# A change to a kernel

A Trainium2 kernel in Tile for eight cores. Each change is traced through the code before it is run; then its result is given, and at the end why.

## The inputs

From the reference program:

~~~python
D_MODEL = 1024
BATCH = 1
SEQ = 512
DEPTH = 2
GRID_W = 64
GLA_HEADS = 4
GLA_DK = 64
GLA_DV = 128
GLA_RANK = 16
GLA_TAU = 16.0
GLA_CHUNK = 64
NA_HEADS = 8
NA_DH = 64
WIN_H = 8
WIN_W = 16
Q_BLOCK_W = 16
K_BLOCK_W = 32
N_EXPERTS = 32
N_GROUPS = 4
EXPERTS_PER_GROUP = N_EXPERTS // N_GROUPS
TOP_K = 2
D_EXPERT = 512
MOE_BLOCK = 128
GLA_QK_W = GLA_HEADS * GLA_DK
GLA_V_W = GLA_HEADS * GLA_DV
NA_W = NA_HEADS * NA_DH
MIX_W = GLA_V_W + NA_W
IN_W = 2 * GLA_QK_W + 2 * GLA_V_W + 2 * GLA_RANK + 3 * NA_W
EPS = 1e-6
NEG = -1e30
kernel_name = "hybrid_gla_natten_grouped_moe_encoder"
_drawn_inputs = setup_float32
def setup_float32(seed: int = 0) -> dict:
    key = jax.random.key(0)
    ks = jax.random.split(key, 20)
    nrm = lambda k, s: jax.random.normal(k, s, jnp.float32)
    D = D_MODEL
    return {
        "x": nrm(ks[0], (BATCH, SEQ, D)),
        "c": nrm(ks[1], (BATCH, D)),
        "w_ada": nrm(ks[2], (DEPTH, D, 6 * D)) * (0.5 * D ** -0.5),
        "b_ada": nrm(ks[3], (DEPTH, 6 * D)) * 0.02,
        "attn_norm": 1.0 + 0.05 * nrm(ks[4], (DEPTH, D)),
        "ffn_norm": 1.0 + 0.05 * nrm(ks[5], (DEPTH, D)),
        "w_in": nrm(ks[6], (DEPTH, D, IN_W)) * D ** -0.5,
        "gla_gate_w": nrm(ks[7], (DEPTH, 2, GLA_RANK, GLA_QK_W)) * GLA_RANK ** -0.5,
        "gla_gate_b": 0.1 * nrm(ks[8], (DEPTH, 2, GLA_QK_W)),
        "gla_out_norm": 1.0 + 0.05 * nrm(ks[9], (DEPTH, GLA_DV)),
        "na_q_norm": 1.0 + 0.05 * nrm(ks[10], (DEPTH, NA_DH)),
        "na_k_norm": 1.0 + 0.05 * nrm(ks[11], (DEPTH, NA_DH)),
        "na_rpb": 0.02 * nrm(ks[12], (DEPTH, NA_HEADS, 2 * WIN_H - 1, 2 * WIN_W - 1)),
        "w_out": nrm(ks[13], (DEPTH, MIX_W, D)) * MIX_W ** -0.5,
        "router_w": nrm(ks[14], (D, N_EXPERTS)) * D ** -0.5,
        "router_b": 0.01 * nrm(ks[15], (N_EXPERTS,)),
        "w1": nrm(ks[16], (DEPTH, N_EXPERTS, D, D_EXPERT)) * D ** -0.5,
        "w3": nrm(ks[17], (DEPTH, N_EXPERTS, D, D_EXPERT)) * D ** -0.5,
        "w2": nrm(ks[18], (DEPTH, N_EXPERTS, D_EXPERT, D)) * D_EXPERT ** -0.5,
    }
def setup_float32(seed=0):
    import zlib
    import numpy as np
    out = dict(_drawn_inputs(seed))
    spreads = {}
    factors = {'na_q_norm': 8.0, 'na_k_norm': 4.388, 'na_rpb': 8.0}
    for name, (base, spread) in spreads.items():
        noise = np.random.default_rng([zlib.crc32(name.encode()), seed]).standard_normal(out[name].shape)
        drawn = base * np.exp(spread * noise) if base else spread * noise
        out[name] = __import__('jax').numpy.asarray(drawn.astype(out[name].dtype))
    for name, factor in factors.items():
        out[name] = (out[name] * factor).astype(out[name].dtype)
    return out
def setup_inputs():
    return {k: jnp.asarray(v).astype(jnp.bfloat16) for k, v in setup_float32(0).items()}
~~~

## The kernel

This version passes the check below. Parts that the changes do not touch are left out, as marked.

~~~python
import numpy as np
import ml_dtypes
import concourse.bass as bass
from concourse import mybir
F32 = mybir.dt.float32
BF = mybir.dt.bfloat16
U16 = mybir.dt.uint16
FP = mybir.dt.float16
ACTF = mybir.ActivationFunctionType
ALU = mybir.AluOpType
AX = mybir.AxisListType
RG = [list(range(8))]
C = 64
I32 = mybir.dt.int32
EPS = 1e-6
NEG = -1e30
BLK = [0, 8, 24, 32]
def input_shard_spec():
    eight = ("core_a", "core_b", "hbm")
    return {
        "gla_gate_w": (None, None, None, ("core_a", "core_b")),
        "gla_gate_b": (None, None, ("core_a", "core_b")),
        "na_rpb": (None, eight, None, None),
        "w1": (None, eight, None, None),
        "w3": (None, eight, None, None),
        "w2": (None, eight, None, None),
    }
# ... lines 28 to 39 left out
    same = (a // 64) == (b // 64)
# ... lines 41 to 53 left out
        mm = np.where(ok, 0.0, NEG)
# ... lines 55 to 65 left out
DUMP = None
def kernel(tc, ins, outs):
# ... lines 68 to 72 left out
    with st:
        EN = mybir.EngineType
        st.enter_context(tc.manual_schedule(engines={EN.PE, EN.Activation, EN.DVE, EN.SP, EN.Pool}))
# ... lines 76 to 78 left out
        sb = st.enter_context(tc.sbuf_pool(name="sb", bufs=1))
        ps = st.enter_context(tc.psum_pool(name="ps", bufs=7))
        pw = st.enter_context(tc.psum_pool(name="pw", bufs=1))
        def T(shape, dt=F32, tag=None, bufs=None, name=None):
            return sb.tile(list(shape), dt, tag=tag or name, name=name or tag, bufs=bufs)
        def PS(name="b", dt=F32):
            return ps.tile([128, 512 if dt == F32 else 1024], dt, tag="b", name=name)
        def dump(nm, ap):
            if DUMP is not None and nm in DUMP:
                dd = nc.dram_tensor("d_" + nm, list(ap.shape), ap.dtype)
                sp.dma_start(out=dd[tuple(slice(None) for _ in ap.shape)], in_=ap)
        def mm(out, lhsT, rhs, start, stop, **kw):
            return pe.matmul(out, lhsT, rhs, start=start, stop=stop, skip_group_check=True, **kw)
        wmz = T([128, 512], BF, name="wmz")
        dve.memset(wmz[:], 0.0)
        wps = pw.tile([128, 512], F32, name="wps")
        def warm(n):
            for _ in range(n):
                mm(wps[:], wmz[:, 0:128], wmz[:], True, True)
# ... lines 98 to 101 left out
        bcol = T([128, 96], F32, name="bcol")
        def CC(k):
            return cst[:, coff[k][0]:coff[k][1]]
        ident, ones = CC("ident"), CC("ones")
        def gate(dma, on):
            tc.add_manual_dep(dma.ins, on.ins.name, mybir.DependencyInfo(mybir.DependencyClass.Sync, mybir.DependencyReason.DATA), reason="load order")
        pend = []
        def ld(out, in_):
            d = sp.dma_start(out=out, in_=in_)
            while pend:
                gate(d, pend.pop())
            return d
        def after(inst):
            pend[:] = [inst]
        zt = T([16, 64], BF, name="zt")
        pool.memset(zt[:], 0.0)
        rpb = [nc.dram_tensor(f"rpbpad{l}", [16, 64], BF) for l in range(2)]
# ... lines 119 to 121 left out
        def load_wada(l, part):
            n, off = ((256, 0), (512, 2048))[part]
            w = T([128, 8, n], BF, tag=f"wada{part}")
            src = ins["w_ada"][l].rearrange("(p k) c -> p k c", p=128)
            for h in range(2 + 2 * part):
                q = 4 - 2 * part
                ld(w[:, q * h:q * h + q], src[:, q * h:q * h + q, bass.ds(pid * n + off, n)])
            return w
# ... lines 130 to 142 left out
        def load_win_b(l, w):
            src = ins["w_in"][l].rearrange("(k p) c -> p k c", p=128)
            hg = (pid // 2) * 64
            w["fm"] = T([128, 8, 4, 128], BF, tag="wfm")
            ld(w["fm"][:, :, 2, 0:64], src[:, :, bass.ds(pid * 64 + 1568, 64)])
            ld(w["fm"][:, :, 2, 64:128], src[:, :, bass.ds(pid * 64 + 2080, 64)])
            ld(w["fm"][:, :, 3, 0:64], src[:, :, bass.ds(pid * 64 + 1024, 64)])
            ld(w["fm"][:, :, 3, 64:128], src[:, :, bass.ds(pid * 64 + 2592, 64)])
            ld(w["zv"][:, :, 128:192], src[:, :, bass.ds(pid * 64 + 512, 64)])
            ld(w["zv"][:, :, 192:256], src[:, :, bass.ds(hg + 256, 64)])
            ld(w["fm"][:, :, 0, 0:64], src[:, :, bass.ds(hg, 64)])
        def dup_win(w):
            for h in range(2):
                pool.tensor_copy(w["fm"][:, :, 1, 64 * h:64 * h + 64], w["zv"][:, :, 192:256])
            pool.tensor_copy(w["fm"][:, :, 0, 64:128], w["fm"][:, :, 0, 0:64])
        def load_wout(l):
            big = T([128, 4, 4, 1024], BF, tag="w2b", name="wout")
            w = big[:, 0:2].rearrange("p a k c -> p (a k) c")
            for h in range(2):
                src = ins["w_out"][l, h * 512:(h + 1) * 512].rearrange("(s p) c -> p s c", p=64)
                for g in range(4):
                    ld(w[h * 64:h * 64 + 64, 2 * g:2 * g + 2], src[:, 2 * g:2 * g + 2])
            return w
        def load_mats(l, ws, *which):
            for e, i in which:
                nm = ("w1", "w3", "w2")[i]
                n = (8, 8, 4)[i]
                if nm not in ws:
                    ws[nm] = T([128, 4, n, 4096 // n], BF, tag=nm + "b", name=nm)
                src = ins[nm][l, e].rearrange("(k p) c -> p k c", p=128)
                for h in range(4):
                    q = n // 4
                    ld(ws[nm][:, e, q * h:q * h + q], src[:, q * h:q * h + q])
# ... lines 176 to 192 left out
        def bcast(out, in_, **kw):
            with tc.collective(replica_groups=RG, shared_outs=[out], sems=1) as cc:
                (r,) = cc.sems
                inc = cc.remote_dma_broadcast_einops(out, in_, remote_sem=r, **kw)
                cc.wait_inc(r, inc, acquire=[out])
# ... lines 198 to 224 left out
        def hp_group(k2):
            hp = PS("hp", FP)
            for k in (2 * k2, 2 * k2 + 1):
                for t in range(4):
                    o = (k % 2) * 512 + t * 128
                    pe.transpose(hp[:, o:o + 128], xn[:, t, k * 128:(k + 1) * 128], idh[:])
                hps.append(hp[:, (k % 2) * 512:(k % 2) * 512 + 512])
        def mod_send(m):
            bcast(m[1][:], m[0][:], repeat="R p j -> S p R j")
        def mod_mv(l, w, part, go=True):
            n = (2, 4)[part]
            mp = PS("mp")
# ... lines 237 to 245 left out
            return mod, i_
        def mod_post(l, part, mod):
            n = (2, 4)[part]
            mv = mod[:].rearrange("p r j -> p (r j)")
            o = 48 * l + 16 * part
            dve.tensor_tensor(mv, mv, bcol[:, o:o + 8 * n], ALU.add)
            return mv
        def mod_a(l, mod):
            mv = mod_post(l, 0, mod)
            s1 = T([128, 8], F32, tag="s1", bufs=2)
            dve.scalar_tensor_tensor(s1[:], mv[:, 8:16], 1.0, vcol[:, 8 * l:8 * l + 8], ALU.add, ALU.mult)
            return dict(sh1=mv[:, 0:8], s1=s1)
        def mod_b(l, mod, d):
            mv = mod_post(l, 1, mod)
            d.update(g1=mv[:, 0:8], sh2=mv[:, 8:16], sc2=mv[:, 16:24], g2=mv[:, 24:32])
        def mod_c(l, d):
            s2 = T([128, 8], F32, tag="s2", bufs=2)
            dve.scalar_tensor_tensor(s2[:], d["sc2"], 1.0, vcol[:, 16 + 8 * l:24 + 8 * l], ALU.add, ALU.mult)
            wr = T([128, 8, 32], F32, tag="wr", bufs=2)
            pool.tensor_tensor(wr[:], rw32[:], s2[:].unsqueeze(2).to_broadcast([128, 8, 32]), ALU.mult)
            cp = PS("cp")
            for k in range(8):
                mm(cp[0:64, 0:32], d["sh2"][:, k:k + 1].to_broadcast([128, 64]), rw32[:, k, :], k == 0, k == 7)
            cvec = T([64, 32], F32, tag="cvec", bufs=2)
            dve.tensor_copy(cvec[:], cp[0:64, 0:32])
            d["s2"], d["wr"], d["cvec"] = s2, wr, cvec
# ... lines 272 to 343 left out
        def gap0():
            warm(3)
            mod_b(0, md["b0"], mod0)
            xp = PS("xp", BF)
            for k in range(8):
                pe.transpose(xp[:, k * 64:(k + 1) * 64], xo_tok[:, k * 128:(k + 1) * 128], ident[0:64, 0:64])
            act.copy(xT0[:], xp[:, 0:512].rearrange("p (k t) -> p k t", k=8))
            rbp = PS("rbp")
            mm(rbp[0:64, 0:32], ones[0:1, 0:64], rbrow[:], True, True)
            dve.tensor_copy(rbb[:], rbp[0:64, 0:32])
            mod_c(0, mod0)
            warm(1)
        def mid0():
            md["b0"], _ = mod_mv(0, wadab0, 1)
        def gap1():
            warm(3)
            mod_b(1, md["b1"][1], mod1)
            mod_c(1, mod1)
            warm(4)
        def mixer(l, hT, w, bt, gap, hook, mid, hook2):
            def fm(i):
                o = PS("fm")
                for k in ((0, 2, 1, 3, 4, 5, 7, 6) if l == 0 and i == 2 else range(8)):
                    rhs = hT[:, k, :]
                    if i >= 2:
                        rhs = rhs.rearrange("p (r b c) -> p b r c", r=8, b=8)
                    mm(o[:], w["fm"][:, k, i, :], rhs, k == 0, k == (6 if l == 0 and i == 2 else 7))
                return o
# ... lines 372 to 381 left out
            mm(msp[:], CC("bd64"), sq[:], True, True)
            za = T([128, 512], F32, tag="f2", bufs=8, name="za")
            zh = [z[:].rearrange("p (t c) -> p t c", t=2)[:, :, 0:128] for z in zv]
            vh = [z[:].rearrange("p (t c) -> p t c", t=2)[:, :, 128:256].rearrange("p t (a c) -> p t a c", a=2) for z in zv]
# ... lines 386 to 390 left out
            for h in range(2):
                dve.scalar_tensor_tensor(la[:, 2 * h:2 * h + 2], zh[h], 0.0,
                                         za[:, 256 * h:256 * h + 256].rearrange("p (t c) -> p t c", t=2), ALU.min, ALU.subtract)
            rsn = T([128, 512], F32, tag="f2", bufs=8, name="rsn")
            rsqrt(nc, act, rsn[:], msp[:], 1.0, EPS)
            qp = fm(0)
            qT = T([64, 512], FP, tag="h1", bufs=10, name="qT")
            kT = T([64, 512], FP, tag="h1", bufs=10, name="kT")
            dve.scalar_tensor_tensor(qT[:], nap[0:64, :], vcol[0:64, 32 + l:33 + l], rsn[0:64, :], ALU.mult, ALU.mult)
            dve.scalar_tensor_tensor(kT[:], nap[64:128, :], vcol[64:128, 32 + l:33 + l], rsn[64:128, :], ALU.mult, ALU.mult)
            bfm = PS("bfm")
            ekp = PS("ekp")
            ekv = ekp[:].rearrange("p (t c) -> p t c", t=4)
            mm(ekv[:, :, 0:64], CC("ef"), la[:, :, 0:64], True, True)
            mm(ekv[:, :, 64:128], CC("eb"), la[:, :, 64:128], True, True)
            scp = PS("scp")
            for c in range(4):
                mm(bfm[0:64, c * 128:(c + 1) * 128], la[:, c, 0:64], CC("trif"), True, True)
                mm(scp[0:64, 2 * c:2 * c + 2], la[:, c, 0:64], CC("scf"), True, True)
            for c in range(4):
                mm(bfm[64:128, c * 128:(c + 1) * 128], la[:, c, 64:128], CC("trib"), True, True)
                mm(scp[64:128, 2 * (3 - c):2 * (3 - c) + 2], la[:, c, 64:128], CC("scb"), True, True)
            ek = T([128, 4, 2, 64], BF, tag="h1", bufs=10, name="ek")
            act.activation(ek[:], ekp[:].rearrange("p (t a c) -> p t a c", t=4, a=2), ACTF.Exp)
# ... lines 415 to 417 left out
            for h in range(2):
                act.copy(vk[:, 2 * h:2 * h + 2], vh[h])
            ea = T([128, 512], F32, tag="f2", bufs=8, name="ea")
            eb = T([128, 512], F32, tag="f2", bufs=8, name="eb")
            act.activation(ea[:], bfm[:], ACTF.Exp)
            act.activation(eb[:], bfm[:], ACTF.Exp, scale=-1.0)
            kh = T([128, 4, 2, 64], BF, tag="h1", bufs=10, name="kh")
            dve.tensor_tensor(kh[:], ek[:], vk[:, :, 1:2, :].to_broadcast([128, 4, 2, 64]), ALU.mult)
            nmax = T([128, 4], F32, tag="nmax")
            nsum = T([128, 4], F32, tag="nsum")
            P = T([128, 4, 256], FP, tag="f2", bufs=8, name="Pna")
            nas = []
            for h in range(2):
                sp_ = PS("nas")
                nas.append(sp_)
                for j in range(2):
                    n = 2 * h + j
                    mm(sp_[:, j * 256:(j + 1) * 256], CC("anti"), bt[:, [0, 1, 1, 2][n]], j == 0, False)
                for j in range(2):
                    n = 2 * h + j
                    mm(sp_[:, j * 256:(j + 1) * 256], qT[:, n * 128:(n + 1) * 128], kT[:, BLK[n] * 8:BLK[n] * 8 + 256], False, True)
            up = PS("up")
            upv = up[:, 0:256].rearrange("p (s c) -> p s c", s=4)
            for c in range(4):
                mm(upv[0:64, c, :], kh[:, c, 0, :], vk[:, c, 0, :], True, True)
                mm(upv[64:128, 3 - c, :], kh[:, c, 1, :], vk[:, c, 0, :], True, True)
            qd = T([128, 512], BF, tag="h1", bufs=10, name="qd")
            kd = T([128, 512], BF, tag="h1", bufs=10, name="kd")
            dve.scalar_tensor_tensor(qd[:], ea[:], 1e30, qp[:], ALU.min, ALU.mult)
            for h in range(2):
                dve.tensor_reduce(nmax[:, 2 * h:2 * h + 2], nas[h][:].rearrange("p (j k) -> p j k", j=2), AX.X, ALU.max, negate=True)
                for j in range(2):
                    n = 2 * h + j
                    act.activation(P[:, n], nas[h][:, j * 256:(j + 1) * 256], ACTF.Exp, bias=nmax[:, n:n + 1], accum_out=nsum[:, n:n + 1])
            U = T([128, 3, 64], F32, tag="U")
            act.copy(U[:], upv[:, 0:3, :])
            kp = fm(1)
            mid()
            dve.scalar_tensor_tensor(kd[:], eb[:], 1e30, kp[:], ALU.min, ALU.mult)
            dve.reciprocal(nsum[:], nsum[:])
            for n in range(4):
                dve.tensor_scalar(P[:, n], P[:, n], nsum[:, n:n + 1], None, ALU.mult)
            dve.scalar_tensor_tensor(U[:, 1], U[:, 0], sce[:, 1, 0:1], U[:, 1], ALU.mult, ALU.add)
            dve.scalar_tensor_tensor(U[:, 2], U[:, 1], sce[:, 2, 0:1], U[:, 2], ALU.mult, ALU.add)
            for s_ in range(1, 4):
                dve.tensor_scalar(Sc[0:64, s_, :], U[0:64, s_ - 1, :], sce[0:64, s_, 1:2], None, ALU.mult)
# ... lines 464 to 466 left out
            for c in range(4):
                cs = slice(c * 128, (c + 1) * 128)
                mm(sfp[:, cs], kd[0:64, cs], qd[0:64, cs], True, True)
                mm(sbp[:, cs], kd[64:128, cs], qd[64:128, cs], True, True)
            ggp = fm(3)
            ptp = PS("ptp", FP)
            for i in range(8):
                pe.transpose(ptp[:, i * 128:(i + 1) * 128], P[:, i // 2, 128 * (i % 2):128 * (i % 2) + 128], idh[:])
            sT = T([128, 4, 128], BF, tag="h1", bufs=10, name="sT")
            act.copy(sT[:], sfp[:].rearrange("p (c i) -> p c i", c=4))
            dve.copy_predicated(sT[:], CC("mkb").bitcast(U16).unsqueeze(1).to_broadcast([128, 4, 128]), sbp[:].rearrange("p (c i) -> p c i", c=4))
            vT = T([128, 512], FP, tag="h1", bufs=10, name="vT")
            act.copy(vT[64:128, :], ggp[64:128, :])
            ge = T([64, 512], F32, tag="f2", bufs=8, name="ge")
            act.activation(ge[:], ggp[0:64, :], ACTF.Exp, scale=-1.0)
            act.activation(ge[:], ge[:], ACTF.Ln, bias=1.0)
            act.activation(ge[:], ge[:], ACTF.Exp, scale=-1.0)
            vnp = PS("vnp", FP)
            for i in range(7):
                pe.transpose(vnp[:, i * 64:(i + 1) * 64], vT[64:128, i * 64:i * 64 + 128], idh[64:128, 64:128])
            PT = T([128, 8, 128], FP, tag="f2", bufs=8, name="PTna")
            pv = ptp[:].rearrange("p (i q) -> p i q", i=8)
            dve.tensor_copy(PT[:], pv[:])
            vn = T([128, 7, 64], FP, tag="h1", bufs=10, name="vn")
            dve.tensor_copy(vn[:], vnp[:, 0:448].rearrange("p (i c) -> p i c", i=7))
            on = PS("on")
            og = PS("og")
            for c in range(4):
                cs = slice(c * 128, (c + 1) * 128)
                mm(og[0:64, cs], vk[:, c, 0, :], sT[:, c, :], True, False)
                mm(og[0:64, cs], Sc[:, c, :], qd[:, cs], False, True)
            for n in range(4):
                for h in range(2):
                    mm(on[64:128, n * 128:(n + 1) * 128], vn[:, BLK[n] // 8 + 2 * h, :], PT[:, 2 * n + h, :], h == 0, h == 1)
            dve.tensor_tensor(send[0:64, :, 64:128].rearrange("p r (b c) -> p b r c", b=8), ggp[0:64, :].rearrange("p (b r c) -> p b r c", b=8, r=8),
                              ge[:].rearrange("p (b r c) -> p b r c", b=8, r=8), ALU.mult)
            act.copy(send[0:64, :, 0:64], og[0:64, :].rearrange("p (r t) -> p r t", r=8))
            onv = on[64:128, :].rearrange("p (b r c) -> p b r c", b=8, r=8)
            sdv = send[64:128, :, 0:64].rearrange("p r (b c) -> p b r c", b=8)
            i_s = act.copy(sdv, onv)
            hook2(i_s)
            recv = T([128, 8, 128], BF, tag="f2", bufs=8, name="recv")
            bcast(recv[:], send[:], rearrange="R p S f -> S p R f")
            gap()
            return recv
        def attn_out(l, recv, xT, mod, wout):
            rv = recv[0:64].rearrange("p (h a) f -> p h a f", a=2)
            sqr = T([64, 4, 2, 64], BF, tag="h1", bufs=10, name="sqr")
            act.activation(sqr[:], rv[:, :, :, 0:64], ACTF.Square)
            for a in range(2):
                dve.scalar_tensor_tensor(rv[:, :, a, 64:128], rv[:, :, a, 64:128], vcol[0:64, 34 + 2 * l + a:35 + 2 * l + a],
                                         rv[:, :, a, 0:64], ALU.mult, ALU.mult)
            sp4 = PS("sp4")
            for a in range(2):
# ... lines 521 to 523 left out
            for h in range(2):
                dve.tensor_tensor(rv[:, 2 * h:2 * h + 2, :, 0:64], rv[:, 2 * h:2 * h + 2, :, 64:128], s4[:, 2 * h:2 * h + 2].unsqueeze(2).to_broadcast([64, 2, 2, 64]), ALU.mult)
            x1 = T([128, 8, 64], F32, tag="xT", bufs=2)
            sq = T([128, 8, 64], BF, tag="h1", bufs=10, name="sqo")
            ops = [PS("wo"), PS("wo")]
            for g, h in ((0, 0), (0, 1), (1, 0), (1, 1)):
# ... lines 530 to 532 left out
                if g == 1:
                    for m in range(4):
                        k = 4 * h + m
                        dve.scalar_tensor_tensor(x1[:, k], ops[h][:, m * 64:(m + 1) * 64], mod["g1"][:, k:k + 1], xT[:, k], ALU.mult, ALU.add)
                    hs = slice(4 * h, 4 * h + 4)
                    act.activation(sq[:, hs], x1[:, hs], ACTF.Square)
# ... lines 539 to 556 left out
        def moe(l, x1, sq1, mod, ws, last, hook, mida, midb, mide, late, lasth):
# ... lines 558 to 560 left out
            for h in range(2):
                for k in range(4 * h, 4 * h + 4):
                    mm(lp[0:64, 0:32], x1[:, k, :], mod["wr"][:, k, :], k == 0, k == 7)
                for k in range(4 * h, 4 * h + 4):
                    mm(p2[0:64, 0:1], sq1[:, k, :], ones[:, 0:1], k == 0, k == 7)
# ... lines 566 to 571 left out
            act.activation(r[:, 0:64], r[:, 0:64], ACTF.Exp, scale=-0.5)
            t = T([128, 8, 64], F32, tag="f2", bufs=8, name="wot")
            bc = lambda ap, a, b: ap[:, a:b].unsqueeze(2).to_broadcast([128, b - a, 64])
            rb = lambda a, b: r[:, 0:64].unsqueeze(1).to_broadcast([128, b - a, 64])
            pool.tensor_tensor(t[:, 5:8], x1[:, 5:8], bc(mod["s2"], 5, 8), ALU.mult)
            lg = T([64, 32], F32, tag="lg")
            dve.scalar_tensor_tensor(lg[:], lp[0:64, 0:32], r[0:64, 64:65], mod["cvec"][:], ALU.mult, ALU.add)
            act.activation(lg[:], lg[:], ACTF.Exp, scale=-1.0)
            h2 = T([128, 8, 64], FP, tag="h1", bufs=10, name="h2own")
            dve.tensor_tensor(t[:, 0:5], x1[:, 0:5], rb(0, 5), ALU.mult)
            for k in (3, 4):
                act.activation(h2[:, k], t[:, k], ACTF.Identity, bias=mod["sh2"][:, k:k + 1], scale=mod["s2"][:, k:k + 1])
            dve.tensor_tensor(t[:, 0:3], t[:, 0:3], bc(mod["s2"], 0, 3), ALU.mult)
            dve.tensor_tensor(h2[:, 0:3], t[:, 0:3], bc(mod["sh2"], 0, 3), ALU.add)
            pool.tensor_tensor(t[:, 5:8], t[:, 5:8], rb(5, 8), ALU.mult)
            pool.tensor_tensor(h2[:, 5:8], t[:, 5:8], bc(mod["sh2"], 5, 8), ALU.add)
            g4 = lambda ap: ap.rearrange("p (g e) -> p g e", g=4)
            dve.tensor_scalar(lg[:], lg[:], 1.0, None, ALU.add)
            dve.reciprocal(lg[:], lg[:])
            sel = T([64, 4, 8], F32, tag="sel")
            dve.tensor_tensor(sel[:], g4(lg[:]), g4(rbb[:]), ALU.add)
            m8 = T([64, 4, 8], F32, tag="m8")
            for g in range(4):
                dve.max(m8[:, g], sel[:, g])
            gs = T([64, 4], F32, tag="gs")
            gm = T([64, 1], F32, tag="gm")
            dve.tensor_tensor(gs[:], m8[:, :, 0], m8[:, :, 1], ALU.add)
            dve.tensor_reduce(gm[:], gs[:], AX.X, ALU.max)
            dve.tensor_scalar(gs[:], gs[:], gm[:], 1e30, ALU.is_lt, ALU.mult)
            dve.tensor_tensor(gs[:], gs[:], m8[:, :, 1], ALU.add)
            mk = T([64, 4, 8], F32, tag="mk")
            dve.tensor_tensor(mk[:], sel[:], gs[:].unsqueeze(2).to_broadcast([64, 4, 8]), ALU.is_ge)
            gsum = T([64, 1], F32, tag="gsum")
            dve.scalar_tensor_tensor(mk[:], mk[:], 1.0, g4(lg[:]), ALU.mult, ALU.mult, accum_out=gsum[:])
            dve.reciprocal(gsum[:], gsum[:])
            G = T([128, 32], BF, tag="G")
            for h in range(2):
                i_g = dve.tensor_scalar(G[64 * h:64 * h + 64], mk[:].rearrange("p g e -> p (g e)"), gsum[:], None, ALU.mult)
            dump(f"G{l}", G[:])
            Gr = T([128, 8, 4], BF, tag="Gr")
            tp = PS("tkp", FP)
            for k in range(8):
                h, j = k // 4, k % 4
                pe.transpose(tp[64 * h:64 * h + 64, j * 128:(j + 1) * 128], h2[:, k, :], idh[:])
            ht = T([128, 512], FP, tag="h1", bufs=10, name="htok")
            act.copy(ht[:], tp[:, 0:512])
            h2a = T([128, 8, 512], FP, tag="g8", bufs=4, name="h2all")
            with tc.collective(replica_groups=RG, shared_outs=[Gr[:], h2a[:]], sems=3) as cc:
                ra, rb, rc = cc.sems
                ib = cc.remote_dma_broadcast_einops(h2a[:, :, 0:256], ht[:, 0:256], remote_sem=rb, repeat="R p f -> S p R f")
                ia = cc.remote_dma_broadcast_einops(Gr[:], G[:], remote_sem=ra, rearrange="R p (S e) -> S p R e")
                ic = cc.remote_dma_broadcast_einops(h2a[:, :, 256:512], ht[:, 256:512], remote_sem=rc, repeat="R p f -> S p R f")
                cc.wait_inc(ra, ia, acquire=[Gr[:]])
                cc.wait_inc(rb, ib, acquire=[h2a[:, :, 0:256]])
                cc.wait_inc(rc, ic, acquire=[h2a[:, :, 256:512]])
            mida()
            msk = T([128, 32], BF, tag="msk")
            hook(i_g)
            dve.tensor_scalar(msk[:], Gr[:].rearrange("p r e -> p (r e)"), 0.0, None, ALU.is_gt)
            rk = PS("rk")
            mm(rk[:, 0:32], CC("btri"), msk[:], True, False)
            for d in range(1, 8):
                mm(rk[:, 4 * d:32], CC("bones"), msk[:, 0:32 - 4 * d], False, d == 7)
            for R in range(8):
                mm(rk[:, 64:68], CC("bones"), msk[:, 4 * R:4 * R + 4], False, R == 7)
            r1 = T([128, 32, 2], BF, tag="r1")
            dve.scalar_tensor_tensor(r1[:], rk[:, 0:32].unsqueeze(2).to_broadcast([128, 32, 2]), 1.0,
                                     msk[:].unsqueeze(2).to_broadcast([128, 32, 2]), ALU.add, ALU.mult)
            P = T([128, 8, 4, C], BF, tag="g8", bufs=4, name="P")
            iov = CC("iota").rearrange("p (c b) -> p c b", b=2).unsqueeze(1)
            def onehot(q):
                pq = P[:, 2 * q:2 * q + 2].rearrange("p r e (c b) -> p (r e) c b", b=2)
                dve.tensor_tensor(pq, iov[:, :, 0:C // 2].to_broadcast([128, 8, C // 2, 2]),
                                  r1[:, 8 * q:8 * q + 8, :].unsqueeze(2).to_broadcast([128, 8, C // 2, 2]), ALU.is_equal)
            onehot(0)
            cnt = T([128, 4], F32, tag="cnt")
            cmx = T([128, 1], F32, tag="cmx")
            hot = T([128, 4], F32, tag="hot")
            hix = T([128, 1], F32, tag="hix")
            hii = T([128, 1], I32, tag="hii")
            r4 = T([128, 8, 2], BF, tag="r4")
            r4e = T([128, 8, 2, 4], BF, tag="r4e")
            g4 = T([64, 8], BF, tag="g4")
            g4e = T([64, 8, 4], BF, tag="g4e")
            hbc = hot[:].unsqueeze(1)
            dve.scalar_tensor_tensor(cnt[:], CC("i04"), 0.125, rk[:, 64:68], ALU.mult, ALU.add)
            onehot(1)
            dve.tensor_reduce(cmx[:], cnt[:], AX.X, ALU.max)
            onehot(2)
            dve.tensor_scalar(hot[:], cnt[:], cmx[:], None, ALU.is_ge)
            onehot(3)
            dve.tensor_tensor(r4e[:], r1[:].rearrange("p (r e) b -> p r b e", e=4), hbc.unsqueeze(1).to_broadcast([128, 8, 2, 4]), ALU.mult)
            dve.tensor_reduce(r4[:], r4e[:], AX.X, ALU.add)
            P4 = T([128, 8, C], BF, tag="h1", bufs=10, name="P4")
            dve.tensor_tensor(P4[:].rearrange("p r (c b) -> p r c b", b=2), iov[:, :, C // 2:C].to_broadcast([128, 8, C // 2, 2]),
                              r4[:].unsqueeze(2).to_broadcast([128, 8, C // 2, 2]), ALU.is_equal)
            dve.scalar_tensor_tensor(cnt[:], hot[:], 1.0, CC("i04"), ALU.mult, ALU.mult, accum_out=hix[:])
            dve.tensor_copy(hii[:], hix[:])
            midb()
            PG = T([64, 32, C], BF, tag="g8", bufs=4, name="PG")
            PG4 = T([64, 8, C], BF, tag="h1", bufs=10, name="PG4")
            pool.tensor_tensor(PG[:], P[0:64].rearrange("p r e c -> p (r e) c"),
                               Gr[0:64].rearrange("p r e -> p (r e)").unsqueeze(2).to_broadcast([64, 32, C]), ALU.mult)
            pool.tensor_tensor(g4e[:], Gr[0:64], hot[0:64].unsqueeze(1).to_broadcast([64, 8, 4]), ALU.mult)
            PT = T([128, 3, 512], BF, tag="PT")
            def ptrans():
                for ti in range(2):
                    tp = PS("ptt", BF)
                    for R in range(8):
                        pe.transpose(tp[:, R * 64:R * 64 + 64], PG[:, 4 * R + 2 * ti:4 * R + 2 * ti + 2, :].rearrange("p e c -> p (e c)"), ident[0:64, 0:64])
                    (dve.tensor_copy, act.copy)[ti](PT[:, ti], tp[:, 0:512])
            def ptrans4():
                tp = PS("ptt", BF)
                for R in range(8):
                    pe.transpose(tp[0:64, R * 64:R * 64 + 64], PG4[:, R, :], ident[0:64, 0:64])
                act.copy(PT[0:64, 2], tp[0:64, 0:512])
            XT = T([128, 8, 4 * C], FP, tag="g8", bufs=4, name="XT")
            for g in range(2):
                A, B = PS("gA"), PS("gB")
                for i in range(2):
                    j = 2 * g + i
                    for R in range(8):
                        mm(A[:, 256 * i:256 * i + 256], h2a[0:64, R, j * 128:(j + 1) * 128], P[0:64, R].rearrange("p e c -> p (e c)"), R == 0, R == 7)
                        mm(B[:, 256 * i:256 * i + 256], h2a[64:128, R, j * 128:(j + 1) * 128], P[64:128, R].rearrange("p e c -> p (e c)"), R == 0, R == 7)
                act.copy(XT[:, 2 * g:2 * g + 2], A[:].rearrange("p (i c) -> p i c", i=2))
                dve.tensor_copy(XT[:, 2 * g + 4:2 * g + 6], B[:].rearrange("p (i c) -> p i c", i=2))
            dve.tensor_reduce(g4[:], g4e[:], AX.X, ALU.add)
            pool.tensor_tensor(PG4[:], P4[0:64], g4[:].unsqueeze(2).to_broadcast([64, 8, C]), ALU.mult)
            XT4 = T([128, 8, C], FP, tag="h1", bufs=10, name="XT4")
            A, B = PS("gA"), PS("gB")
            for j in range(4):
                for R in range(8):
                    mm(A[:, C * j:C * j + C], h2a[0:64, R, j * 128:(j + 1) * 128], P4[0:64, R], R == 0, R == 7)
                    mm(B[:, C * j:C * j + C], h2a[64:128, R, j * 128:(j + 1) * 128], P4[64:128, R], R == 0, R == 7)
            act.copy(XT4[:, 0:4], A[:, 0:4 * C].rearrange("p (i c) -> p i c", i=4))
            dve.tensor_copy(XT4[:, 4:8], B[:, 0:4 * C].rearrange("p (i c) -> p i c", i=4))
            y = T([128, 2, 1024], BF, tag="g8", bufs=4, name="y")
            y4 = T([64, 1024], BF, tag="f2", bufs=8, name="y4")
            hms = [None] * 4
            w1, w3, w2 = ws["w1"], ws["w3"], ws["w2"]
            hv = nc.values_load(hii[0:1, 0:1], engines=(mybir.EngineType.PE,), min_val=0, max_val=3)
            def silu(h1, h3, n, p):
                sg = T([128, 512], F32, tag="f2", bufs=8, name="sg")
                sv = sg[0:p, 0:n]
                act.activation(sv, h1, ACTF.Exp, scale=-1.0)
                act.activation(sv, sv, ACTF.Ln, bias=1.0)
                act.activation(sv, sv, ACTF.Exp, scale=-1.0)
                dve.tensor_tensor(sv, sv, h1, ALU.mult)
                hm = T([128, 512], BF, tag="h1", bufs=10, name="hm")
                dve.tensor_tensor(hm[0:p, 0:n], sv, h3, ALU.mult)
                return hm
            def g1(e):
                h1, h3 = PS("h1"), PS("h3")
                for w, h in ((w1, h1), (w3, h3)):
                    for m in range(4):
                        for k in range(8):
                            mm(h[:, m * C:(m + 1) * C], w[:, e, k, m * 128:(m + 1) * 128], XT[:, k, e * C:(e + 1) * C], k == 0, k == 7)
                hms[e] = silu(h1[:, 0:4 * C], h3[:, 0:4 * C], 4 * C, 128)
            def g1x():
                h1, h3 = PS("h1"), PS("h3")
                for w, h in ((w1, h1), (w3, h3)):
                    for k in range(8):
                        mm(h[0:64, :], XT4[:, k, :], w[:, bass.ds(hv, 1), k, :].rearrange("p a c -> p (a c)"), k == 0, k == 7)
                return silu(h1[0:64, :], h3[0:64, :], 512, 64)
            def trx(hm4):
                tp = PS("hmt", BF)
                for m in range(4):
                    pe.transpose(tp[:, C * m:C * m + C], hm4[0:64, m * 128:(m + 1) * 128], ident[0:64, 0:64])
                hT4 = T([128, 4, C], BF, tag="h1", bufs=10, name="hT4")
                dve.tensor_copy(hT4[:], tp[:, 0:4 * C].rearrange("p (m c) -> p m c", m=4))
                return hT4
            def g2(p):
                for nh in range(2):
                    yp = PS("yp")
                    for m in range(4):
                        for i in range(2):
                            mm(yp[64 * i:64 * i + 64, :], hms[2 * p + i][:, m * C:(m + 1) * C], w2[:, 2 * p + i, m, nh * 512:(nh + 1) * 512], m == 0, m == 3)
                    (act.copy if nh == 0 else dve.tensor_copy)(y[:, p, nh * 512:(nh + 1) * 512], yp[:])
            def g2x(hT4):
                for nh in range(2):
                    yp = PS("yp")
                    for m in range(4):
                        mm(yp[0:64, :], hT4[:, m, :], w2[:, bass.ds(hv, 1), m, nh * 512:(nh + 1) * 512].rearrange("p a c -> p (a c)"), m == 0, m == 3)
                    (act.copy if nh == 0 else dve.tensor_copy)(y4[:, nh * 512:(nh + 1) * 512], yp[0:64, :])
            for e in range(4):
                g1(e)
            hm4 = g1x()
            ptrans()
            ptrans4()
            mide()
            g2(0)
            hT4 = trx(hm4)
            g2(1)
            g2x(hT4)
            cbs = {}
            def comb(k, es):
                if k not in cbs:
                    cbs[k] = PS("cb")
                for e in es:
                    if e < 2:
                        mm(cbs[k][:], y[:, e, k * 128:(k + 1) * 128], PT[:, e, :], e == 0, False)
                    else:
                        mm(cbs[k][:], y4[:, k * 128:(k + 1) * 128], PT[0:64, 2, :], False, True)
            late()
            for k in range(4):
                comb(k, range(2))
            x2 = T([128, 8, 64], BF if last else F32, tag="h1" if last else "xT", bufs=10 if last else 2, name="x2")
            sq2 = None if last else T([128, 8, 64], BF, tag="h1", bufs=10, name="sqo")
            Ys = T([128, 4096], BF, tag="g8", bufs=4, name="Ys")
            YR = T([128, 4096], BF, tag="g8", bufs=4, name="YR")
            PCS = ((0, 4), (4, 6), (6, 8))
            for a, b in PCS:
                reg = Ys[:, a * 512:b * 512].rearrange("p (s k t) -> p s k t", s=8, t=64)
                for k in range(a, b):
                    if k >= 4:
                        comb(k, range(2))
                for k in range(a, b):
                    comb(k, [2])
                for k in range(a, b):
                    src = cbs[k][:].rearrange("p (s t) -> p s t", s=8)
                    sc = mod["g2"][:, k:k + 1]
                    if k % 2 == 0:
                        act.activation(reg[:, :, k - a, :], src, ACTF.Copy, scale=sc)
                    else:
                        dve.tensor_scalar(reg[:, :, k - a, :], src, sc, None, ALU.mult)
                bcast(YR[:, a * 512:b * 512].rearrange("p (r f) -> p r f", r=8), Ys[:, a * 512:b * 512].rearrange("p (s f) -> p s f", s=8),
                      rearrange="R p S f -> S p R f")
            lasth()
            for a, b in PCS:
                hs = slice(a, b)
                yp = PS("ysum")
                n = (b - a) * 64
                for R in range(8):
                    mm(yp[:, 0:n], ident, YR[:, a * 512 + R * n:a * 512 + R * n + n], R == 0, R == 7)
                dve.tensor_tensor(x2[:, hs], yp[:, 0:n].rearrange("p (m t) -> p m t", t=64), x1[:, hs], ALU.add)
                if not last:
                    act.activation(sq2[:, hs], x2[:, hs], ACTF.Square)
                else:
                    tp = PS("xop", BF)
                    for k in range(b - a):
                        pe.transpose(tp[0:64, k * 128:(k + 1) * 128], x2[:, a + k, :], ident)
                    xo = T([64, 512], BF, tag="h1", bufs=10, name="xo")
                    act.copy(xo[:, 0:2 * n], tp[0:64, 0:2 * n])
                    fin = T([64, 8, 512], BF, tag="g8", bufs=4, name="fin")
                    fv = fin[:].rearrange("p r f -> p (r f)")[:, 0:16 * n].rearrange("p (r f) -> p r f", r=8)
                    bcast(fv, xo[:, 0:2 * n], repeat="R p f -> S p R f")
                    sp.dma_start(out=outs[0][0].rearrange("(r t) f -> t r f", r=8)[:, :, a * 128:b * 128], in_=fv)
            return x2, sq2
        win1 = {}
        st1 = {}
        def hk0(i_):
            pass
        def hk1(i_):
            after(i_)
            win1.update(load_win_a(1))
            load_mats(0, moe0, (2, 0), (2, 1), (3, 0))
            st1["wada"] = load_wada(1, 0)
        def hk2(i_):
            after(i_)
            load_mats(0, moe0, (3, 1), (0, 2), (1, 2), (2, 2), (3, 2))
            st1["wadab"] = load_wada(1, 1)
            load_win_b(1, win1)
        def mida0():
            def f():
                md["a1"], _ = mod_mv(1, st1["wada"], 0, False)
            prep_wz(win1, 1, f)
        def midb0():
            warm(2)
        def mide0():
            mod_send(md["a1"])
        def late1():
            mod1.update(mod_a(1, md["a1"][1]))
            md["b1"], _ = mod_mv(1, st1["wadab"], 1, False)
        def lasth0():
            mod_send(md["b1"])
# ... lines 847 to 849 left out
        dump("x1", x1[:])
        x2, sq2 = moe(0, x1, sq1, mod0, moe0, False, hk2, mida0, midb0, mide0, late1, lasth0)
        dump("x2", x2[:])
        u1 = T([128, 8, 64], F32, tag="f2", bufs=8, name="u1")
        for h in range(2):
            hs = slice(4 * h, 4 * h + 4)
            (pool, dve)[h].tensor_tensor(u1[:, hs], x2[:, hs], mod1["s1"][:, hs].unsqueeze(2).to_broadcast([128, 4, 64]), ALU.mult)
        r = ssum(sq2, False)
        ho = T([128, 8, 64], FP, tag="h1", bufs=10, name="h2own")
        bck = lambda ap, a, b: ap[:, a:b].unsqueeze(2).to_broadcast([128, b - a, 64])
        bcr = lambda a, b: r[:, 0:64].unsqueeze(1).to_broadcast([128, b - a, 64])
        for eng, a, b in ((dve, 0, 5), (pool, 5, 8)):
            eng.tensor_tensor(u1[:, a:b], u1[:, a:b], bcr(a, b), ALU.mult)
            eng.tensor_tensor(ho[:, a:b], u1[:, a:b], bck(mod1["sh1"], a, b), ALU.add)
        warm(14)
        hT1 = T([128, 8, 512], FP, tag="g8", bufs=4, name="hT")
        hv = hT1[:].rearrange("p k (r t) -> p k r t", r=8)
        with tc.collective(replica_groups=RG, shared_outs=[hT1[:]], sems=2) as cc:
            ra, rb = cc.sems
            ia = cc.remote_dma_broadcast_einops(hv[:, 0:4], ho[:, 0:4], remote_sem=ra, repeat="R p k t -> S p k R t")
            ib = cc.remote_dma_broadcast_einops(hv[:, 4:8], ho[:, 4:8], remote_sem=rb, repeat="R p k t -> S p k R t")
            cc.wait_inc(ra, ia, acquire=[hv[:, 0:4]])
            cc.wait_inc(rb, ib, acquire=[hv[:, 4:8]])
        dup_win(win1)
        moe1 = {}
        def hk3(i_):
            after(i_)
            st1["wout"] = load_wout(1)
            load_mats(1, moe1, (0, 0), (0, 1), (1, 0), (1, 1))
        def hk4(i_):
            after(i_)
            load_mats(1, moe1, (2, 0), (2, 1), (3, 0))
        def hk5(i_):
            after(i_)
            load_mats(1, moe1, (3, 1), (0, 2), (1, 2), (2, 2), (3, 2))
        recv = mixer(1, hT1, win1, biasT[1], gap1, hk3, lambda: None, hk4)
        x3, sq3 = attn_out(1, recv, x2, mod1, st1["wout"])
        dump("x3", x3[:])
        moe(1, x3, sq3, mod1, moe1, True, hk5, lambda: warm(10), lambda: warm(2), lambda: None, lambda: None, lambda: None)
def rsqrt(nc, act, out, in_, scale, eps):
    act.activation(out, in_, ACTF.Ln, scale=scale, bias=eps)
    act.activation(out, out, ACTF.Exp, scale=-0.5)
~~~

## The check

Each version is built for the chip and then run in the instruction-level simulator with its race detector on. The run must end, and the outputs must be finite and agree with the reference within bounds. A version can fail by a data race, a semaphore race, a deadlock, NaN or inf, wrong values, a read of memory that it has not written, or a refusal by the build. The simulator fills memory that was never written with NaN and refuses most reads of bytes that still belong to an earlier tile. Tile gives a tile its slot at its first write; tiles of one tag take their slots in the order in which the code first writes them, while other ready work may be reordered; a deadlock over slots is found when the kernel is built.

## Change 1, to the kernel above

~~~diff
--- before.py
+++ after.py
@@ -647,8 +647,9 @@
             cnt = T([128, 4], F32, tag="cnt")
             cmx = T([128, 1], F32, tag="cmx")
             hot = T([128, 4], F32, tag="hot")
-            hix = T([128, 1], F32, tag="hix")
-            hii = T([128, 1], I32, tag="hii")
+            hix = T([128, 2], F32, tag="hix")
+            hii = T([128, 2], I32, tag="hii")
+            ovr = T([128, 4], F32, tag="ovr")
             r4 = T([128, 8, 2], BF, tag="r4")
             r4e = T([128, 8, 2, 4], BF, tag="r4e")
             g4 = T([64, 8], BF, tag="g4")
@@ -665,7 +666,9 @@
             P4 = T([128, 8, C], BF, tag="h1", bufs=10, name="P4")
             dve.tensor_tensor(P4[:].rearrange("p r (c b) -> p r c b", b=2), iov[:, :, C // 2:C].to_broadcast([128, 8, C // 2, 2]),
                               r4[:].unsqueeze(2).to_broadcast([128, 8, C // 2, 2]), ALU.is_equal)
-            dve.scalar_tensor_tensor(cnt[:], hot[:], 1.0, CC("i04"), ALU.mult, ALU.mult, accum_out=hix[:])
+            dve.scalar_tensor_tensor(r4e[:, 0, 0, :], hot[:], 1.0, CC("i04"), ALU.mult, ALU.mult, accum_out=hix[:, 0:1])
+            dve.scalar_tensor_tensor(ovr[:], hot[:], -float(C), cnt[:], ALU.mult, ALU.add)
+            dve.tensor_reduce(hix[:, 1:2], ovr[:], AX.X, ALU.max)
             dve.tensor_copy(hii[:], hix[:])
             midb()
             PG = T([64, 32, C], BF, tag="g8", bufs=4, name="PG")
@@ -705,21 +708,87 @@
                     mm(B[:, C * j:C * j + C], h2a[64:128, R, j * 128:(j + 1) * 128], P4[64:128, R], R == 0, R == 7)
             act.copy(XT4[:, 0:4], A[:, 0:4 * C].rearrange("p (i c) -> p i c", i=4))
             dve.tensor_copy(XT4[:, 4:8], B[:, 0:4 * C].rearrange("p (i c) -> p i c", i=4))
-            y = T([128, 2, 1024], BF, tag="g8", bufs=4, name="y")
-            y4 = T([64, 1024], BF, tag="f2", bufs=8, name="y4")
-            hms = [None] * 4
-            w1, w3, w2 = ws["w1"], ws["w3"], ws["w2"]
-            hv = nc.values_load(hii[0:1, 0:1], engines=(mybir.EngineType.PE,), min_val=0, max_val=3)
-            def silu(h1, h3, n, p):
-                sg = T([128, 512], F32, tag="f2", bufs=8, name="sg")
+            def silu(h1, h3, n, p, sg=None, hm=None):
+                if sg is None:
+                    sg = T([128, 512], F32, tag="f2", bufs=8, name="sg")
+                    hm = T([128, 512], BF, tag="h1", bufs=10, name="hm")
                 sv = sg[0:p, 0:n]
                 act.activation(sv, h1, ACTF.Exp, scale=-1.0)
                 act.activation(sv, sv, ACTF.Ln, bias=1.0)
                 act.activation(sv, sv, ACTF.Exp, scale=-1.0)
                 dve.tensor_tensor(sv, sv, h1, ALU.mult)
-                hm = T([128, 512], BF, tag="h1", bufs=10, name="hm")
                 dve.tensor_tensor(hm[0:p, 0:n], sv, h3, ALU.mult)
                 return hm
+            def extra_passes(OV, w1, w3, w2):
+                A, B, h1, h3 = PS("gA"), PS("gB"), PS("h1"), PS("h3")
+                tp = PS("ptx", BF)
+                rk2, yp, cx = B, A, B
+                Px = T([128, 8, C], BF, tag="h1", bufs=10, name="Px")
+                PGx = T([64, 8, C], BF, tag="h1", bufs=10, name="PGx")
+                Xx = T([128, 8, C], FP, tag="h1", bufs=10, name="Xx")
+                PTx = T([64, 512], BF, tag="h1", bufs=10, name="PTx")
+                hm = T([128, 512], BF, tag="h1", bufs=10, name="hmx")
+                yx = T([64, 1024], BF, tag="f2", bufs=8, name="yx")
+                sg = T([128, 512], F32, tag="f2", bufs=8, name="sgx")
+                mm(rk2[:, 0:32], CC("btri"), msk[:], True, False)
+                for d in range(1, 8):
+                    mm(rk2[:, 4 * d:32], CC("bones"), msk[:, 0:32 - 4 * d], False, d == 7)
+                rkf = T([128, 8, 4], F32, tag="rkf")
+                rkx = T([128, 8, 4], F32, tag="rkx")
+                lim = T([128, 4], F32, tag="lim")
+                lmx = T([128, 1], F32, tag="lmx")
+                lmi = T([128, 1], I32, tag="lmi")
+                hb = hot[:].unsqueeze(1).to_broadcast([128, 8, 4])
+                rv = rkf[:].rearrange("p r e -> p (r e)")
+                dve.scalar_tensor_tensor(rv, rk2[:, 0:32], 1.0, msk[:], ALU.add, ALU.mult)
+                dve.tensor_scalar(rkx[:], rkf[:], C + 0.5, None, ALU.is_gt)
+                dve.tensor_tensor(rkx[:], rkx[:], hb, ALU.mult)
+                dve.scalar_tensor_tensor(rkx[:].rearrange("p r e -> p (r e)"), rv, 2 * C + 0.5,
+                                         rkx[:].rearrange("p r e -> p (r e)"), ALU.is_lt, ALU.mult)
+                dve.tensor_scalar(rkx[:], rkx[:], -1.0, 1.0, ALU.mult, ALU.add)
+                dve.tensor_tensor(rkf[:], rkf[:], rkx[:], ALU.mult)
+                dve.tensor_scalar(lim[:], ovr[:], C + 0.5, None, ALU.is_gt)
+                dve.tensor_tensor(lim[:], lim[:], cnt[:], ALU.mult)
+                dve.tensor_reduce(lmx[:], lim[:], AX.X, ALU.max)
+                dve.tensor_copy(lmi[:], lmx[:])
+                dve.memset(OV[:], 0.0)
+                top = nc.values_load(lmi[0:1, 0:1], min_val=0, max_val=512)
+                with tc.For_i(C, top, C):
+                    dve.tensor_scalar(rkf[:], rkf[:], -float(C), None, ALU.add)
+                    for e in range(4):
+                        dve.tensor_tensor(Px[:], CC("iota")[:, 0:C].unsqueeze(1).to_broadcast([128, 8, C]),
+                                          rkf[:, :, e].unsqueeze(2).to_broadcast([128, 8, C]), ALU.is_equal)
+                        pool.tensor_tensor(PGx[:], Px[0:64], Gr[0:64, :, e:e + 1].to_broadcast([64, 8, C]), ALU.mult)
+                        for j in range(4):
+                            for R in range(8):
+                                mm(A[:, C * j:C * j + C], h2a[0:64, R, j * 128:(j + 1) * 128], Px[0:64, R], R == 0, R == 7)
+                                mm(B[:, C * j:C * j + C], h2a[64:128, R, j * 128:(j + 1) * 128], Px[64:128, R], R == 0, R == 7)
+                        act.copy(Xx[:, 0:4], A[:, 0:4 * C].rearrange("p (i c) -> p i c", i=4))
+                        dve.tensor_copy(Xx[:, 4:8], B[:, 0:4 * C].rearrange("p (i c) -> p i c", i=4))
+                        for R in range(8):
+                            pe.transpose(tp[0:64, R * 64:R * 64 + 64], PGx[:, R, :], ident[0:64, 0:64])
+                        act.copy(PTx[:], tp[0:64, 0:512])
+                        for w, h in ((w1, h1), (w3, h3)):
+                            for m in range(4):
+                                for k in range(8):
+                                    mm(h[:, m * C:(m + 1) * C], w[:, e, k, m * 128:(m + 1) * 128], Xx[:, k, :], k == 0, k == 7)
+                        silu(h1[:, 0:4 * C], h3[:, 0:4 * C], 4 * C, 128, sg, hm)
+                        for nh in range(2):
+                            for m in range(4):
+                                mm(yp[0:64, :], hm[:, m * C:(m + 1) * C], w2[:, e, m, nh * 512:(nh + 1) * 512], m == 0, m == 3)
+                            act.copy(yx[:, nh * 512:(nh + 1) * 512], yp[0:64, :])
+                        for k in range(8):
+                            mm(cx[:], yx[:, k * 128:(k + 1) * 128], PTx[:], True, True)
+                            dve.tensor_tensor(OV[:, k, :], OV[:, k, :], cx[:], ALU.add)
+            hms = [None] * 4
+            hv = nc.values_load(hii[0:1, 0:1], engines=(mybir.EngineType.PE,), min_val=0, max_val=3)
+            w1, w3, w2 = ws["w1"], ws["w3"], ws["w2"]
+            OV = T([128, 8, 512], BF, tag="g8", bufs=4, name="OV")
+            nov = nc.values_load(hii[0:1, 1:2], min_val=0, max_val=512)
+            with tc.If(nov > C, preferred_fallthrough_block=False):
+                extra_passes(OV, w1, w3, w2)
+            y = T([128, 2, 1024], BF, tag="g8", bufs=4, name="y")
+            y4 = T([64, 1024], BF, tag="f2", bufs=8, name="y4")
             def g1(e):
                 h1, h3 = PS("h1"), PS("h3")
                 for w, h in ((w1, h1), (w3, h3)):
@@ -779,6 +848,7 @@
             sq2 = None if last else T([128, 8, 64], BF, tag="h1", bufs=10, name="sqo")
             Ys = T([128, 4096], BF, tag="g8", bufs=4, name="Ys")
             YR = T([128, 4096], BF, tag="g8", bufs=4, name="YR")
+            nv = nc.values_load(hii[0:1, 1:2], engines=(mybir.EngineType.DVE,), min_val=0, max_val=512)
             PCS = ((0, 4), (4, 6), (6, 8))
             for a, b in PCS:
                 reg = Ys[:, a * 512:b * 512].rearrange("p (s k t) -> p s k t", s=8, t=64)
@@ -794,6 +864,10 @@
                         act.activation(reg[:, :, k - a, :], src, ACTF.Copy, scale=sc)
                     else:
                         dve.tensor_scalar(reg[:, :, k - a, :], src, sc, None, ALU.mult)
+                with tc.If(nv > C, preferred_fallthrough_block=False):
+                    for k in range(a, b):
+                        dve.scalar_tensor_tensor(reg[:, :, k - a, :], OV[:, k, :].rearrange("p (s t) -> p s t", s=8), mod["g2"][:, k:k + 1],
+                                                 reg[:, :, k - a, :], ALU.mult, ALU.add)
                 bcast(YR[:, a * 512:b * 512].rearrange("p (r f) -> p r f", r=8), Ys[:, a * 512:b * 512].rearrange("p (s f) -> p s f", s=8),
                       rearrange="R p S f -> S p R f")
             lasth()
~~~

### Trace

1. Hunks in order.
 - (a) `hix` and `hii` widen to two columns; new `ovr` [128,4] F32.
 - (b) The hot-index product goes to `r4e[:, 0, 0, :]` instead of `cnt`; `ovr` is computed; its maximum goes to `hix[:, 1:2]`.
 - (c) `silu` takes optional tiles.
 - (d) `extra_passes` is added: five tiles of tag "b", five of tag "h1", two of tag "f2", small tiles `rkf, rkx, lim, lmx, lmi`, and a dynamic loop.
 - (e) `hv` is loaded, then `nov` on all engines, then an `If`; `OV` (tag "g8") is created before `y`.
 - (f) `nv` is loaded on DVE, with a DVE `If` per piece that adds `OV` into `reg`.

2. Hunk (b), values. Old `cnt` was overwritten by the product; now it must survive. `ovr = hot * -64 + cnt` reads it intact, because the product lands in `r4e`. Is `r4e` still wanted? Its only reader is `dve.tensor_reduce(r4[:], r4e[:], ...)`, earlier on the same engine, and the access history covers the overwrite. Shapes are [128,4] on all three operands. The accumulator output is F32 and holds one of 0 to 3, exact even after bf16 rounding.

3. Range of `hii[:, 1]`. `cnt` is a count plus 0, 0.125, 0.25 or 0.375. `hot` marks one expert because those fractions break ties. With counts 70, 40, 30, 20, `ovr` is about 6, 40, 30, 20 and the maximum about 40. With a hot count of 30, its `ovr` is negative, but the other three are at least 0, so `min_val=0` holds. The upper bound is 512. A count of exactly 64 gives at most 64.375, which becomes 64 under rounding or truncation, so `nov > C` is false; 65 makes it true. That is the right threshold: the first pass holds 64 per expert and the hot one has 64 more through `P4`.

4. Is the branch taken in the check? The version before has no path past 64, or 128 for the hot expert, and agrees with the reference. A dropped token would alter outputs there, so a taken branch is unlikely on this data. The body must still build and be correct.

5. Tag "g8", four slots of 8192 bytes. First writes in a layer's MoE are `h2all`, `P`, `PG`, `XT`, then `OV` (`dve.memset(OV[:], 0.0)`), `y`, `Ys`, `YR`. `OV` is 8·512·2 = 8192 bytes, so the slot size stays. Who frees a slot for `OV`? `h2a` is read later inside the loop by `mm(A[:, C * j...], h2a[0:64, R, ...])`; `PG` is read later by `ptrans`; `XT` by `g1`. If `OV` had to take the oldest slot, the memset would wait for reads behind it. `P`, however, has its last readers before the branch: `PG`, and the gathers into `XT`. Allocation is from a pool of free slots, not by strict rotation, so `OV` gets the slot of `P`.

6. Following tiles. `y` is first written in `g2(0)`, after the branch, so `h2a` is free. `Ys` comes after `ptrans` and `g1`; `PG` and `XT` are both free, so `Ys` and `YR` fit. Live then: `y`, `OV`, `Ys`, `YR`, exactly four. In the last layer `fin` comes after all three pieces, when `y`, `OV` and `Ys` are finished. In layer 0 `hT` also comes later. No cycle appears.

7. Tag "b", seven banks. `extra_passes` uses `A, B, h1, h3, tp`, five. Before it, every gather bank has been evacuated by `act.copy` or `dve.tensor_copy`, and `rk` had its last read in `cnt`. Afterwards `g1` starts with two. Five fit.

8. Tag "h1", ten slots. Live across the branch: `PG4` and `XT4`; `P4` is done after its gathers and `htok` after its send. Adding `Px, PGx, Xx, PTx, hmx` gives seven, or nine with stragglers. Tag "f2", eight slots: `yx` and `sgx`, with `wot` and `recv` finished. Fits.

9. Body, by hand. `rkf` becomes the one-based rank times mask. Hot ranks in 65..128 are zeroed through `rkx`. `top` is the largest count among experts whose `ovr` exceeds 64.5. For 70 in a non-hot expert the loop runs at 64 only: `rkf - 64` gives 1..6, matched against the first 64 entries of `iota`, as `onehot` does. For 200 in the hot expert, trips at 64, 128, 192 cover ranks 129..192 and 193..200. Sensible.

10. Operands. `A` as `yp` and `B` as `cx` are reused only after their copies, in tracked order. `pool.tensor_tensor(PGx...)` has only SBUF operands. Transposes are bf16 into a bf16 bank with even unit-step runs. Each VectorE instruction has at most one PSUM input; `silu` passes `sv` in SBUF with one of `h1`, `h3`. Groups sharing `A` run one after another, each with its own start, so no open partial sum loses its bits.

11. Unwritten reads? `OV` is written only when `nov > C`, read only when `nv > C`. Both load `hii[0:1, 1:2]`, which nothing rewrites between, so the conditions agree on a core. A skipped first branch is followed by three skipped reads, and NaN cannot enter.

12. Cross-core effects. Cores may branch differently. No collective or remote DMA is inside either `If`, so a taken branch only delays peers. Inputs of the body (`h2a`, `Gr`) were acquired earlier, and the weight loads were issued on SP before the branch, the last of them by `hook(i_g)`.

13. Semaphores. In the second `If` only DVE works: it reads `reg`, written partly by ACT (even k), then the broadcast reads `Ys`. Would the broadcast wait for an increment that a skipped body never makes? Tile generates all semaphores and treats an `If` as a unit, so the join is its duty; no hand-made wait crosses it. The loop's semaphore resets sit behind all-engine barriers, and the loop is inside the untaken branch.

14. Moved `hv`: PE loads it after `hii`'s write and uses it in `g1x` and `g2x`; nothing rewrites it. `silu` creates `hm` earlier, but its first write stays in place.

15. Space: new small tiles add roughly 300 to 500 bytes per partition. The total cannot be formed since `_consts` and other allocations are left out.

16. Weighing. No certain fault was found. The riskiest access is `OV`, taking a fifth "g8" tile while `h2a`, `PG` and `XT` live; it closes on `P` having its last reads in the gathers. Remaining risk is the build of a branch with a nested loop under `manual_schedule`, mostly as a deadlock or refusal. The forecast is a pass.

Verdict before the run: it passes the check (chance of passing: 73 in 100).

### Result

The version passed the check.

## Why change 1 passed

A near version deadlocked:

~~~text
concourse.bass_interp.DeadlockException: Deadlock detected!
Tile Px_1241 (needed by I-1188, BassTileConditionalBlock from kernel.py::788) is waiting for a slot of tag 'h1' of pool 'sb' (bufs=10); only 2 of that tag's slots are held (by PG4_1015, XT4_1094), but this control-flow block can't start until as many are free as its body uses.
If the tiles on a line above must be live at the same time, raise bufs= for their tag or give some of them another tag.
Core 0, ins I-2021, InstMatmult from kernel.py::91 deadlocked waiting for instruction I-1188, BassTileConditionalBlock from kernel.py::788 to start in instruction I-2021
[cut]
~~~

From that version to this one:

~~~diff
--- before.py
+++ after.py
@@ -709,6 +709,8 @@
             act.copy(XT4[:, 0:4], A[:, 0:4 * C].rearrange("p (i c) -> p i c", i=4))
             dve.tensor_copy(XT4[:, 4:8], B[:, 0:4 * C].rearrange("p (i c) -> p i c", i=4))
-            def silu(h1, h3, n, p):
-                sg = T([128, 512], F32, tag="f2", bufs=8, name="sg")
+            def silu(h1, h3, n, p, sg=None, hm=None):
+                if sg is None:
+                    sg = T([128, 512], F32, tag="f2", bufs=8, name="sg")
+                    hm = T([128, 512], BF, tag="h1", bufs=10, name="hm")
                 sv = sg[0:p, 0:n]
                 act.activation(sv, h1, ACTF.Exp, scale=-1.0)
@@ -716,9 +718,17 @@
                 act.activation(sv, sv, ACTF.Exp, scale=-1.0)
                 dve.tensor_tensor(sv, sv, h1, ALU.mult)
-                hm = T([128, 512], BF, tag="h1", bufs=10, name="hm")
                 dve.tensor_tensor(hm[0:p, 0:n], sv, h3, ALU.mult)
                 return hm
             def extra_passes(OV, w1, w3, w2):
-                rk2 = PS("rk2")
+                A, B, h1, h3 = PS("gA"), PS("gB"), PS("h1"), PS("h3")
+                tp = PS("ptx", BF)
+                rk2, yp, cx = B, A, B
+                Px = T([128, 8, C], BF, tag="h1", bufs=10, name="Px")
+                PGx = T([64, 8, C], BF, tag="h1", bufs=10, name="PGx")
+                Xx = T([128, 8, C], FP, tag="h1", bufs=10, name="Xx")
+                PTx = T([64, 512], BF, tag="h1", bufs=10, name="PTx")
+                hm = T([128, 512], BF, tag="h1", bufs=10, name="hmx")
+                yx = T([64, 1024], BF, tag="f2", bufs=8, name="yx")
+                sg = T([128, 512], F32, tag="f2", bufs=8, name="sgx")
                 mm(rk2[:, 0:32], CC("btri"), msk[:], True, False)
                 for d in range(1, 8):
@@ -747,11 +757,7 @@
                     dve.tensor_scalar(rkf[:], rkf[:], -float(C), None, ALU.add)
                     for e in range(4):
-                        Px = T([128, 8, C], BF, tag="h1", bufs=10, name="Px")
                         dve.tensor_tensor(Px[:], CC("iota")[:, 0:C].unsqueeze(1).to_broadcast([128, 8, C]),
                                           rkf[:, :, e].unsqueeze(2).to_broadcast([128, 8, C]), ALU.is_equal)
-                        PGx = T([64, 8, C], BF, tag="h1", bufs=10, name="PGx")
                         pool.tensor_tensor(PGx[:], Px[0:64], Gr[0:64, :, e:e + 1].to_broadcast([64, 8, C]), ALU.mult)
-                        Xx = T([128, 8, C], FP, tag="h1", bufs=10, name="Xx")
-                        A, B = PS("gA"), PS("gB")
                         for j in range(4):
                             for R in range(8):
@@ -760,23 +766,17 @@
                         act.copy(Xx[:, 0:4], A[:, 0:4 * C].rearrange("p (i c) -> p i c", i=4))
                         dve.tensor_copy(Xx[:, 4:8], B[:, 0:4 * C].rearrange("p (i c) -> p i c", i=4))
-                        tp = PS("ptx", BF)
                         for R in range(8):
                             pe.transpose(tp[0:64, R * 64:R * 64 + 64], PGx[:, R, :], ident[0:64, 0:64])
-                        PTx = T([64, 512], BF, tag="h1", bufs=10, name="PTx")
                         act.copy(PTx[:], tp[0:64, 0:512])
-                        h1, h3 = PS("h1"), PS("h3")
                         for w, h in ((w1, h1), (w3, h3)):
                             for m in range(4):
                                 for k in range(8):
                                     mm(h[:, m * C:(m + 1) * C], w[:, e, k, m * 128:(m + 1) * 128], Xx[:, k, :], k == 0, k == 7)
-                        hm = silu(h1[:, 0:4 * C], h3[:, 0:4 * C], 4 * C, 128)
-                        yx = T([64, 1024], BF, tag="f2", bufs=8, name="yx")
+                        silu(h1[:, 0:4 * C], h3[:, 0:4 * C], 4 * C, 128, sg, hm)
                         for nh in range(2):
-                            yp = PS("yp")
                             for m in range(4):
                                 mm(yp[0:64, :], hm[:, m * C:(m + 1) * C], w2[:, e, m, nh * 512:(nh + 1) * 512], m == 0, m == 3)
                             act.copy(yx[:, nh * 512:(nh + 1) * 512], yp[0:64, :])
                         for k in range(8):
-                            cx = PS("cx")
                             mm(cx[:], yx[:, k * 128:(k + 1) * 128], PTx[:], True, True)
                             dve.tensor_tensor(OV[:, k, :], OV[:, k, :], cx[:], ALU.add)
~~~

The extra passes sit in `with tc.If(nov > C, ...)`, and the message states the deciding rule: a control-flow block "can't start until as many are free as its body uses". Slots that the body would recycle inside itself therefore do not help it to start.

In the near version, `Px`, `PGx`, `Xx`, `PTx` and silu's `hm` were created inside `for e in range(4)`. That makes 5 × 4 = 20 tiles of tag "h1" against ten slots. `PG4` and `XT4` held two, leaving eight, and the block waited for ever. Whether the tool counts 20 or some other figure above eight is not printed. `PG4` and `XT4` are read only after the branch, by `ptrans4` and `g1x`, so they could not free their slots first; the matmul named in the message was itself waiting for the block to start.

This version creates the five once, before the loop, and passes `sg, hm` into `silu`, so the demand is five beside two held: seven of ten. Tag "b" likewise drops from 1 + 4 × 15 = 61 PSUM tiles to five of seven, with `rk2, yp, cx = B, A, B` reusing banks. Reuse inside the loop is then ordinary dependency order on one tile.

The near version was refused while building, so nothing reached a chip.

The trace in hindsight. Step 8 decided it: "Adding `Px, PGx, Xx, PTx, hmx` gives seven" is correct, and the message confirms `PG4` and `XT4` as the two held. Step 7's five of seven banks also holds. Neither states that a block needs the slots that its body has yet to take free before it starts; that rule comes only from the message. Step 16 ranked `OV` in "g8" above the "h1" count, where the near version broke.

Step 8's "nine with stragglers" and step 4's untaken branch are guesses, and step 13 leans on the latter. Step 15 names left-out allocations. The pass settles the doubts about space and about building a loop nested in the `If`. It does not show that the body computes correctly if the data never enter it.

To carry over. When tiles are used inside an If or a loop body, count the tiles of each tag that the body uses over its unrolled Python loops, wherever they are created, add the others held across the block by later readers, and compare the sum with `bufs`: within it, the slots suffice for the block to start.
